# A change to a kernel

A Trainium2 kernel in Tile. Each change is traced through the code before it is run; then its result is given, and at the end why.

## The inputs

From the reference program:

~~~python
D_MODEL = 1024
BATCH = 1
SEQ = 1024
DEPTH = 1
DEC_BATCH = 8
DEC_SEQ = 8
PAST_LEN = 8192
PAGE_SIZE = 128
SGU_WIDTH = D_MODEL
SGU_GROUPS = 4
SGU_CHUNK = 128
MLSTM_WIDTH = D_MODEL
MLSTM_HEADS = 4
MLSTM_DK = MLSTM_WIDTH // MLSTM_HEADS
MLSTM_DV = MLSTM_WIDTH // MLSTM_HEADS
MLSTM_CHUNK = 128
POOL_WIDTH = D_MODEL
POOL_WINDOWS = (2, 4, 8, 16)
POOL_GROUPS = 4
POOL_BUF = 15
N_BRANCH = 3
EPS = 1e-6
IN_SIZES = (N_BRANCH * D_MODEL, SGU_WIDTH, SGU_WIDTH, SGU_WIDTH,
            MLSTM_WIDTH, MLSTM_WIDTH, MLSTM_WIDTH, MLSTM_WIDTH, MLSTM_WIDTH,
            MLSTM_HEADS, MLSTM_HEADS, POOL_WIDTH, POOL_WIDTH)
N_IN = sum(IN_SIZES)
kernel_name = "gated_sgu_mlstm_pool_decoder_step"
_first_inputs = setup_inputs
_narrow_inputs = setup_inputs
~~~

The reference program's inputs, by name, type and shape:

~~~text
x_prompt: float32 [1, 1024, 1024]
x_sample: float32 [8, 8, 1024]
c_prompt: float32 [1, 1024]
c_sample: float32 [8, 1024]
state_mlstm_C: float32 [1, 8, 4, 256, 256]
state_mlstm_n: float32 [1, 8, 4, 256]
state_mlstm_m: float32 [1, 8, 4]
state_pool: float32 [1, 8, 15, 1024]
w_mod: float32 [1, 1024, 3072]
b_mod: float32 [1, 3072]
norm_g: float32 [1, 1024]
w_in: float32 [1, 1024, 13320]
b_if: float32 [1, 8]
sgu_ln_g: float32 [1, 1024]
sgu_ln_b: float32 [1, 1024]
w_sgu: float32 [1, 4, 128, 128]
b_sgu: float32 [1, 4, 128]
mlstm_norm_g: float32 [1, 1024]
w_pool: float32 [1, 4, 256, 256]
pool_scale: float32 [1, 1024]
w_br_a: float32 [1, 1024, 1024]
w_br_b: float32 [1, 1024, 1024]
w_br_c: float32 [1, 1024, 1024]
w_out: float32 [1, 1024, 1024]
final_norm_g: float32 [1024]
~~~

## The kernel

This version passes the check below. Parts that the changes do not touch are left out, as marked.

~~~python
import numpy as np
import concourse.bacc as bacc
import concourse.bass as bass
import concourse.tile as tile
from concourse import mybir
from concourse.bass_utils import run_bass_kernel_spmd
F32 = mybir.dt.float32
F32R = mybir.dt.float32r
AF = mybir.ActivationFunctionType
ALU = mybir.AluOpType
PSUM = bass.MemoryType.PSUM
DRAM = bass.MemoryType.DRAM
D = 1024
TP = 1024
NB = 8
TS = 64
T = TP + TS
NH = 4
KT = 8
EPS = 1e-6
NEG = -1e30
GROUPS = ((0, 364), (364, 362), (726, 362))
# ... lines 23 to 27 left out
PW = 264
HT = 272
MG7 = 5
PACE = 1.5
class Stream:
# ... lines 33 to 41 left out
        self.live = 0
        self.units = 0
# ... lines 44 to 46 left out
    def add(self, src, cols=256, seven=False):
# ... lines 48 to 55 left out
    def raw(self, name):
        self.live += 1
        return self.kb.wraw.tile([128, 528], F32, tag="raw", name=self.kb.nm(name))
    def load(self):
        if self.nload >= len(self.loads):
            return
        p, q = self.loads[self.nload]
        t = p["raw"][q] = self.raw("raw")
        if p["seven"]:
            kh, f = ((0, 0), (0, 1), (1, 1), (1, 0))[q]
            self.kb.nc.sync.dma_start(t[:, :512], p["src"][kh, f])
        else:
            c = p["cols"]
            self.kb.nc.sync.dma_start(t[:, : 2 * c].rearrange("p (k c) -> p k c", c=c), p["src"][:, q * 2 : q * 2 + 2, :])
        self.nload += 1
    def fetch(self, want):
        while self.nload < min(want, len(self.loads)):
            if self.live >= self.RAW - 1 and self.nload >= self.steps[self.nprep][2]:
                p, j, _ = self.steps[self.nprep]
# ... lines 75 to 77 left out
    def flush(self):
        if self.pending is not None:
            lo, src, hi = self.pending
            self.pending = None
            self.kb.V.tensor_tensor(out=lo, in0=src, in1=hi.bitcast(F32), op=ALU.subtract)
    def step(self):
# ... lines 84 to 89 left out
        raw = p["raw"]
        n = 512 if p["seven"] else 2 * p["cols"]
        V = kb.V
# ... lines 93 to 110 left out
        hi, lo = (kb.wsp.tile([128, 528], F32R, tag="u", name=kb.nm(x))[:, :n] for x in ("whi", "wlo"))
# ... lines 112 to 124 left out
        if self.pending is not None and any(self.pending[0] is u[1] for u in p["u"][:n]):
            self.flush()
    def part(self, p, which, k, cols):
# ... lines 128 to 130 left out
    def used(self, p):
        self.units -= len(p["u"])
class Builder:
# ... lines 134 to 138 left out
        self.V = tc.nc.vector
        self.A = tc.nc.scalar
        self.G = tc.nc.gpsimd
        self.PE = tc.nc.tensor
        self.S = tc.nc.sync
        self.side = []
# ... lines 145 to 149 left out
    def nm(self, s):
        self.uid += 1
        return f"{s}_{self.uid}"
    def slot(self, shape, dt=F32, name="s"):
        n = int(np.prod(shape[1:]))
        assert n <= SW, shape
        t = self.slots.tile([128, SW], dt, tag="s", name=self.nm(name))
        v = t[: shape[0], :n]
        if len(shape) == 3:
            v = v.rearrange("p (a b) -> p a b", b=shape[2])
        elif len(shape) == 4:
            v = v.rearrange("p (a b c) -> p a b c", b=shape[2], c=shape[3])
        return v
    def ps(self):
        return self.psum.tile([128, 512], F32, tag="ps", name=self.nm("ps"))
    def const(self, shape, name, dt=F32):
        return self.consts.tile(shape, dt, name=name)
    def cload(self, key, shape=None, src=None):
        src = self.i[key] if src is None else src
        t = self.const(list(shape or src.shape), "c_" + key)
        self.S.dma_start(t, src)
        return t
    def split(self, src, hi, lo):
        self.A.copy(hi, src)
        self.V.tensor_tensor(out=lo, in0=src, in1=hi.bitcast(F32), op=ALU.subtract)
# ... lines 175 to 179 left out
        self.G.tensor_tensor(out=y, in0=x, in1=self.mhalf[:p, :n], op=ALU.pow)
    def rsqrt_end(self, y, x, t):
        self.V.scalar_tensor_tensor(out=t, in0=y, scalar=-0.5, in1=x, op0=ALU.mult, op1=ALU.mult)
        self.V.tensor_tensor(out=t, in0=t, in1=y, op=ALU.mult)
        self.V.scalar_tensor_tensor(out=y, in0=t, scalar=1.5, in1=y, op0=ALU.add, op1=ALU.mult)
    def tick(self, n=1):
        self.advance(self.side2)
        self.owed += n
        while self.owed >= 1:
            self.owed -= 1
            self.advance(self.side)
    @staticmethod
    def advance(lane):
        while lane:
            try:
                next(lane[0])
                return
            except StopIteration:
                lane.pop(0)
    def drain(self):
        while self.side or self.side2:
            self.advance(self.side)
            self.advance(self.side2)
    def prep_some(self, panel, u, total):
        self.st.flush()
        want = -(-NQ * (u + 2) // max(1, total - 1))
        nxt = self.st.queue.index(panel) + 1
        if nxt < len(self.st.queue):
# ... lines 208 to 217 stand in the diff
            fs = slice(f * 128, f * 128 + 128)
            trip = ((0, ah), (0, al), (1, ah))
            for j, (w, a) in enumerate(trip):
                self.PE.matmul(ps[:, :n], part(panel, w, k, fs), a[:, g0 : g0 + n],
                               start=(k == 0 and j == 0), stop=(k == nk - 1 and j == 2))
        if kouter:
            pss = [self.ps() for _ in units]
            for k in range(nk):
                if hook is not None:
                    hook(k)
                for (f, g), p in zip(units, pss):
                    mms(p, f, g, k)
                self.prep_some(panel, k, nk)
            self.st.used(panel)
            for (f, g), p in zip(units, pss):
                evac(f, g, p[:, : GROUPS[g][1]])
            return
        for u, (f, g) in enumerate(units):
            p = self.ps()
            for k in range(nk):
                mms(p, f, g, k)
                if k == nk // 2 - 1:
                    self.tick(self.pace / 2)
# ... lines 241 to 246 stand in the diff
        part = self.st.part
        cs = slice(0, cols)
        for u, t in enumerate(order):
            p = self.ps()
            if t < 8:
                ts = slice(t * 128, t * 128 + 128)
                for k in range(KT):
                    ah, al = acts[k]
                    for j, (a, w) in enumerate(((ah, 0), (ah, 1), (al, 0))):
                        self.PE.matmul(p[:, :cols], a[:, ts], part(panel, w, k, cs),
                                       start=(k == 0 and j == 0), stop=(k == KT - 1 and j == 2))
                    if k == 3:
                        self.tick(self.pace / 2)
                evac(t, p[:, :cols])
            else:
                for k in range(KT):
                    for j in range(2):
                        self.PE.matmul(p[:, :cols], stack[:, k, :], part(panel, j, k, cs),
                                       start=(k == 0 and j == 0), stop=(k == KT - 1 and j == 1))
                r = self.tmp.tile([64, PW], F32, tag="smp", name=self.nm("smp"), bufs=2)
                self.A.copy(r[:, :cols], p[64:128, :cols])
# ... lines 268 to 273 left out
    def seven(self, panel, B, evac, scale=None):
        V, A, PE, st = self.V, self.A, self.PE, self.st
# ... lines 276 to 280 left out
        cut = lambda n: bank[n][:, :, :HT]
        def temp(name):
            return self.tmp.tile([128, 2 * HT], F32, tag="tt", name=self.nm(name), bufs=5).rearrange("p (g n) -> p g n", g=2)
# ... lines 284 to 333 left out
            tc.tile_pool(name="wraw", bufs=Stream.RAW) as self.wraw,
            tc.tile_pool(name="wsp", bufs=2 * Stream.UNITS) as self.wsp,
            tc.tile_pool(name="tmp", bufs=3) as self.tmp,
            tc.tile_pool(name="slots", bufs=34) as self.slots,
# ... lines 338 to 343 left out
    def body(self):
        i = self.i
        self.st = st = Stream(self)
        pan = {}
# ... lines 348 to 363 left out
        self.pan = pan
        self.qd = self.dtile([8, 128, T], "qd")
# ... lines 366 to 378 left out
        self.gated = self.dtile([9, D], "gated")
        tc = self.tc
        with tc.tile_pool(name="psumA", bufs=8, space=PSUM) as self.psum:
            self.start()
        with tc.tile_pool(name="pairs", bufs=1, space=PSUM) as self.pairs:
            self.seven_panels()
        with tc.tile_pool(name="psumB", bufs=8, space=PSUM) as self.psum:
# ... lines 386 to 388 left out
    def start(self):
        i, V, A, G, PE, S = self.i, self.V, self.A, self.G, self.PE, self.S
        smp = slice(TP, T)
        bview = lambda ap: ap.rearrange("p (b j) -> p b j", j=8)
        bcol = lambda ap: ap.unsqueeze(2).to_broadcast([128, 8, 8])
        cnt = {}
# ... lines 395 to 416 stand in the diff
        G.memset(zero, 0.0)
        def keep_warm(n=4):
            p = self.ps()
            for _ in range(n):
                PE.matmul(p[:64, :64], zero, zero, start=True, stop=True)
        keep_warm(20)
        self.mhalf = self.const([128, 16], "mhalf")
# ... lines 424 to 437 stand in the diff
        rs = self.const([128, 9], "rs")
# ... lines 439 to 476 stand in the diff
                if n < 4:
                    V.tensor_scalar(am[:, k, :], v, bmod[:, 1, k : k + 1], ng[:, k : k + 1], ALU.add, ALU.mult)
                else:
# ... lines 480 to 510 stand in the diff
            if part == "high" and k == 0:
                sums.append([self.ps() for _ in range(6)])
            ah, al = xsp[k]
            for u in range(6):
                f, (g0, m) = u // 3, GROUPS[u % 3]
                fs = slice(f * 128, f * 128 + 128)
                for j, (ww, a) in enumerate(((1, al),) if part == "low" else ((1, ah), (0, ah))):
                    PE.matmul(sums[-1][u][:, :m], self.st.part(w, 1 - ww, k, fs), a[:, g0 : g0 + m],
# ... lines 519 to 563 stand in the diff
                    G.dma_start(self.b12d[k, j], t[:, 2 * HT :].bitcast(F32))
        def shift_split():
            self.scs2 = self.slot([128, KT, 64], F32R, name="scs2")
            V.tensor_copy(self.scs2, zero.unsqueeze(1).to_broadcast([128, KT, 64]))
            A.copy(self.scs2[:, :, 0:9], sm)
            V.tensor_tensor(out=self.scs2[:, :, 32:41], in0=sm, in1=self.scs2[:, :, 0:9].bitcast(F32), op=ALU.subtract)
        def shift_mm():
            w = (w0, w1)[nxt("sh")]
            p = self.ps()
            for k in range(KT):
                for j in range(2):
                    PE.matmul(p[:64, :256], self.scs2[:, k, :], self.st.part(w, j, k, slice(0, 256)),
                              start=(k == 0 and j == 0), stop=(k == KT - 1 and j == 1))
# ... lines 577 to 587 stand in the diff
        def raw_rows():
# ... lines 589 to 667 stand in the diff
        t2 = [t[:, half] for t in self.t2[j // 2]]
        self.split(b1, *t2)
        self.t4[j] = b0
        lo, up = slice(0, W), slice(W, T)
        both = lambda t, s: tuple(x[:, s] for x in t)
        self.B[1][j] = both(self.h[j], lo)
        self.B[2][j] = both(self.h[j + 4], lo)
        self.B[3][j] = both(self.h[j + 4], up)
        self.B[4][j] = both(self.h[j], up)
        self.B[5][j] = both(t13, lo)
        self.B[6][j] = tuple(t2)
        self.B[7][j] = both(t13, up)
        yield
    def put_t4(self, j):
        self.split(self.t4.pop(j), *self.B[4][j])
    def seven_panels(self):
        V, A, G, S = self.V, self.A, self.G, self.S
        W = 2 * HT
        view = lambda t: t.rearrange("p (g n) -> p g n", g=2)
        for nm_, n in self.SEVEN:
            if nm_ != "za":
                rows = {}
            def row(f, t, rows=rows):
# ... lines 691 to 697 left out
            def evac(f, t, src, nm_=nm_):
                d = row(f, t)
                if nm_ == "k":
                    if (f, t) == (0, 0):
                        A.mul(d, src, 0.0625)
                    else:
                        A.copy(d, src)
                    done(self.kd, f)
                elif nm_ == "u":
                    A.activation(d, src, AF.Gelu_apprx_tanh)
                elif nm_ == "mg":
                    A.activation(d, src, AF.Tanh, scale=0.5)
                    done(self.mgd, f)
                else:
                    x = self.tmp.tile([128, W], F32, tag="tt", name=self.nm("ev"), bufs=5)
                    x = view(x) if nm_ == "za" else d
                    A.activation(x, src, AF.Tanh, scale=0.5)
# ... lines 715 to 718 left out
            self.seven(self.pan[nm_, n], self.B, evac, 0.0625 if nm_ == "k" else None)
        for j in range(4):
            for m in range(2):
                S.dma_start(self.h[j][m][:, W:].bitcast(F32), self.b12d[j, m])
        self.hs = self.slot([128, KT, 128], F32R, name="hstack")
        for k in (4, 5, 6, 7, 0, 1, 2, 3):
            hh, hl = self.h[k]
# ... lines 726 to 781 stand in the diff
        self.w_sguT = self.slot([128, NH, 128], name="sgc")
        self.bsgu = self.slot([128, 8, 128], name="bsgu")
        S.dma_start(self.w_sguT, i["w_sguT"])
        self.w_sguS = self.cload("w_sguS")
        cm = self.slot([128, 128], name="keep")
        S.dma_start(cm, i["keep"])
        cms = self.slot([64, 64], name="keepS")
        S.dma_start(cms, i["keepS"])
        for j in range(2):
# ... lines 791 to 796 stand in the diff
        self.n0 = self.cload("state_nT")
        self.ngc = self.cload("mnorm_gT")
        self.psc = self.cload("pool_scaleT")
        self.invc = self.const([128, NH, 16], "invc")
        S.dma_start(self.invc, i["invcnt"].partition_broadcast(128))
        for g in range(NH):
# ... lines 803 to 807 left out
        self.drain()
        self.pool_branch()
        self.pace = PACE
        self.gsb = self.const([128, 9, 8], "gsb")
        for n in range(4):
            self.a_panel(self.pan["v", n], self.h, self.hs, self.evac_tok(n, self.vd, "copy"),
                         cols=264 if n == 0 else 256)
            if n == 0:
                self.side += [self.gen_gates(), self.gen_sgu(), self.gen_gate(), self.gen_sample(), self.gen_prompt()]
        for n in range(4):
            self.a_panel(self.pan["ob", n], self.h, self.hs, self.evac_tok(n, self.od, "tanh"))
        self.hs = None
    def evac_tok(self, n, dst, kind):
        V, A = self.V, self.A
        st = {}
        def evac(t, src):
# ... lines 824 to 846 left out
    def gen_sgu(self):
        i, V, A, G, PE, S = self.i, self.V, self.A, self.G, self.PE, self.S
# ... lines 849 to 854 left out
        rs = self.const([128, 9], "ln_rs")
        rt = self.const([128, 9], "ln_rt")
        def load(t):
            m = 128 if t < 8 else 64
            a = self.slot([128, D], name="va")
            S.dma_start(a[:m], self.vad[t * 128 : t * 128 + m])
            return a
# ... lines 862 to 887 left out
        def bias(t, s, b, p):
# ... lines 889 to 899 left out
        a, nxt = load(0), load(1)
# ... lines 901 to 908 left out
        for t in range(9):
# ... lines 910 to 929 left out
            a, nxt = nxt, after
# ... lines 931 to 933 left out
    def gen_gates(self):
        i, V, A, G, PE, S = self.i, self.V, self.A, self.G, self.PE, self.S
        row = lambda nm_: self.slot([NH, T], name=nm_)
# ... lines 937 to 940 left out
        for which, dst in ((0, ir), (1, fr)):
# ... lines 942 to 950 left out
        ab = row("ab")
        V.scalar_tensor_tensor(out=ab, in0=fr, scalar=-1.0, in1=fr, op0=ALU.mult, op1=ALU.max)
        A.activation(ab, ab, AF.Exp, scale=-1.0)
        yield
        A.activation(ab, ab, AF.Ln, bias=1.0)
        V.scalar_tensor_tensor(out=fr, in0=fr, scalar=0.0, in1=ab, op0=ALU.min, op1=ALU.subtract)
# ... lines 957 to 960 left out
        V.tensor_tensor(out=ir, in0=ir, in1=b, op=ALU.subtract)
# ... lines 962 to 965 left out
        mc = self.const([NH, 17], "mc")
# ... lines 967 to 989 left out
        V.tensor_tensor(out=dec, in0=mc[:, :16], in1=me, op=ALU.subtract)
        A.activation(dec, dec, AF.Exp)
        G.dma_start(self.decd, dec)
        V.tensor_tensor(out=mns, in0=me[:, 8:16], in1=b[:, TP + 7 : T : 8], op=ALU.add)
# ... lines 994 to 1001 left out
        V.tensor_tensor(out=b, in0=b, in1=m, op=ALU.add)
        A.activation(b, b, AF.Exp, scale=-1.0)
# ... lines 1004 to 1030 left out
    def pool_branch(self):
        i, V, A, G, S = self.i, self.V, self.A, self.G, self.S
# ... lines 1033 to 1035 left out
        for g in range(4):
# ... lines 1037 to 1042 left out
            def evac_p(f, gr, ps, g=g, pbs=pbs, pss=pss):
                g0, n = GROUPS[gr]
# ... lines 1045 to 1060 left out
            def gen_pool(g=g, w=w, pbs=pbs, pss=pss, wsl=wsl):
                pooled = {}
                gates = {}
                for f in range(2):
                    pb, sb = pbs[f], pss[f]
                    cur, cs = pb, sb
                    bufs = [self.slot([128, 16 + TP], name="pa") for _ in range(2 if w > 2 else 1)]
# ... lines 1068 to 1121 left out
    def merge_gates(self):
        V, A, G, S = self.V, self.A, self.G, self.S
# ... lines 1124 to 1144 left out
        self.acts[x] = []
        self.raws = []
# ... lines 1147 to 1156 left out
        lo = self.slot([128, T], F32R, name="ylo")
        raw = lo.bitcast(F32)
# ... lines 1159 to 1172 left out
        def hook(k):
            if k > 0:
                self.prep_load(x)
                if k > 1:
                    self.prep_split(x)
        return hook
    def lstm_tail(self, c, m, t1, st6, den, h0=0, nh=NH):
        V, G = self.V, self.G
        sm = self.tmp.tile([128, 8, NH], F32, tag="lsm", name=self.nm("lsm"), bufs=2)
# ... lines 1182 to 1184 left out
        r, v, rs, rt = (sm[:m, j, :nh] for j in range(4))
        V.tensor_tensor(out=r, in0=den[:m, :nh], in1=self.cols[:m, 1, c, h0 : h0 + nh], op=ALU.max)
        V.reciprocal(r, r)
        V.tensor_tensor(out=v, in0=r, in1=r, op=ALU.mult)
        V.tensor_tensor(out=v, in0=v, in1=mv[:m, :nh, 1], op=ALU.mult)
# ... lines 1190 to 1193 left out
        V.tensor_tensor(out=rs, in0=rs, in1=r, op=ALU.mult)
# ... lines 1195 to 1198 left out
        V, G, PE = self.V, self.G, self.PE
# ... lines 1200 to 1211 left out
        rb = self.slot([128, 2, NH, m], name="rb")
# ... lines 1213 to 1215 left out
    def gen_prompt(self):
        V, A, G, PE, S = self.V, self.A, self.G, self.PE, self.S
        C = [self.slot([128, 2, 2, 258], name="C") for _ in range(2)]
# ... lines 1219 to 1256 left out
            x["ps"] = self.ps()
# ... lines 1258 to 1270 left out
            V.tensor_tensor(out=E, in0=x["ps"][:, :256].rearrange("p (h t) -> p h t", t=128), in1=E, op=ALU.mult)
# ... lines 1272 to 1323 left out
        nxt = loads(0)
# ... lines 1325 to 1370 left out
    def gen_sample(self):
        i, V, A, G, PE, S = self.i, self.V, self.A, self.G, self.PE, self.S
        m, c, t0 = TS, 8, TP
# ... lines 1374 to 1376 left out
        rb = self.weights_rows(c, m, t0, self.masks)
# ... lines 1378 to 1382 left out
        V.tensor_tensor(out=rb[:m, 0], in0=rb[:m, 0], in1=self.masks.unsqueeze(1).to_broadcast([m, NH, m]), op=ALU.add)
# ... lines 1384 to 1394 left out
        V.tensor_tensor(out=E[:, 1], in0=p[:m, : NH * m].rearrange("p (h t) -> p h t", t=m), in1=E[:, 0], op=ALU.mult)
# ... lines 1396 to 1405 left out
        for j in range(2):
# ... lines 1407 to 1409 left out
            for h in range(2):
                A.activation(kw[:, 2 * j + h, :], p[:m, h * 256 : h * 256 + 256], AF.Copy,
                             scale=self.cols[:m, 2, c, 2 * j + h : 2 * j + h + 1])
# ... lines 1413 to 1421 left out
        t1 = self.slot([64, NH, 258], name="t1")
# ... lines 1423 to 1439 left out
        def load(n):
            if n >= 16:
                return
            h, b2 = divmod(n, 4)
            Ct = pair[n] = self.slot([128, 2, 2, 258], name="C0")
            for b in range(2):
                S.dma_start(Ct[:, b, :, 0:256], i["state_C"][2 * b2 + b, h].rearrange("(d p) e -> p d e", p=128))
            G.tensor_copy(Ct[:, :, :, 256], self.n0[:, h, 2 * b2 : 2 * b2 + 2, :])
            G.memset(Ct[:, :, :, 257:258], 0.0)
# ... lines 1449 to 1468 left out
            u = self.tmp.tile([64, PW], F32, tag="smp", name=self.nm("smp"), bufs=2)
# ... lines 1470 to 1515 left out
        t1 = t2
# ... lines 1517 to 1521 left out
    def finish(self):
        i, V, A, G, S = self.i, self.V, self.A, self.G, self.S
# ... lines 1524 to 1528 left out
        for xi, x in enumerate((2, 0, 1)):
            for n in range(4):
                mg = {}
                def load(f, x=x, xi=xi, n=n, mg=mg):
                    mg[f] = self.slot([128, T], name="mgr")
                    S.dma_start(mg[f], self.mgd[x * 8 + 2 * n + f])
                    if xi == 2:
                        merged[2 * n + f] = self.slot([128, T], F32R, name="merged")
                        S.dma_start(merged[2 * n + f].bitcast(F32), self.merd[2 * n + f])
                def evac(f, g, ps, x=x, xi=xi, n=n, mg=mg, load=load):
                    g0, w = GROUPS[g]
# ... lines 1540 to 1548 left out
                    elif xi == 2:
                        lo = merged[ft]
# ... lines 1551 to 1558 left out
                acts = self.acts[x]
                if n == 2 and xi == 0:
                    self.side2.append(self.prep_y(0))
                if n == 3 and xi == 1:
                    self.drain()
# ... lines 1564 to 1575 left out
        self.acts = None
        acts = [mh[k] for k in range(KT)]
# ... lines 1578 to 1614 left out
        order = (8, 0, 1, 2, 3, 4, 5, 6, 7)
        for n in range(4):
            cs = slice(n * 256, n * 256 + 256)
            def evac(t, src, n=n, cs=cs):
# ... lines 1619 to 1624 left out
                tt = self.tmp.tile([128, 2 * HT], F32, tag="tt", name=self.nm("tt"), bufs=5)
                V.tensor_tensor(out=tt[:m, :256], in0=gt[:m, cs], in1=src, op=ALU.mult)
                V.tensor_tensor(out=x, in0=x, in1=tt[:m, :256], op=ALU.add)
                t2 = self.tmp.tile([128, 2 * HT], F32, tag="tt", name=self.nm("tt"), bufs=5)
                A.activation(t2[:m, :256], x, AF.Square, accum_out=ssq[:m, t, n : n + 1])
                if n == 3:
                    if t != order[0] and not last:
                        final(order[order.index(t) - 1], 1)
                    final(t, 0)
                G.tensor_tensor(out=x, in0=x, in1=fg[:m, cs], op=ALU.mult)
            self.a_panel(self.pan["out", n], acts, mstack, evac, order=order if n == 3 else range(9))
        final(order[-1], 1)
# ... lines 1637 to 1639 left out
_n = 0
for _name, _c0, _cnt in _BLOCKS:
    _PANEL[_name] = _n
    _n += _cnt
Builder.PANEL = _PANEL
Builder.SEVEN = tuple((b, n) for b in ("k", "zb", "zc") for n in range(4)) + tuple(
# ... lines 1646 to 1656 stand in the diff
    f = np.float32
    L = {}
    tok = np.concatenate([a["x_prompt"][0], a["x_sample"].reshape(TS, D)], 0)
    L["x_tok"] = tok
    L["xT"] = tok.T.reshape(8, 128, T)
    c = np.concatenate([a["c_prompt"], a["c_sample"]], 0)
    L["cT"] = c.T.reshape(8, 128, 9).transpose(1, 0, 2)
    wm = a["w_mod"][0]
    sel = np.zeros((64, 9), f)
    sel[np.arange(9), np.arange(9)] = 1.0
    sel[32 + np.arange(9), np.arange(9)] = 1.0
    L["sel"] = sel
    def panels(w):
        n = w.shape[1] // 256
        return w.reshape(8, 128, n, 256).transpose(2, 1, 0, 3)
# ... lines 1672 to 1678 stand in the diff
    L["w_in"] = panels(np.concatenate([wi[:, c0 : c0 + 256 * n] for _, c0, n in _BLOCKS], 1))
    c0 = {b: c for b, c, _ in _BLOCKS}
    w7 = np.concatenate([wi[:, c0[b] : c0[b] + 1024] for b in ("k", "zb", "zc", "u", "za")]
                        + [wi[:, : 256 * MG7]], 1)
    L["w_in7"] = w7.reshape(2, 4, 128, 20 + MG7, 2, 128).transpose(3, 0, 4, 2, 1, 5).reshape(20 + MG7, 2, 2, 128, 512)
    v0 = np.concatenate([wi[:, 8192:8448], wi[:, 11264:11272]], 1)
    L["w_v0"] = v0.reshape(8, 128, 264).transpose(1, 0, 2)
    L["w_br"] = np.concatenate([panels(a[n][0]) for n in ("w_br_a", "w_br_b", "w_br_c")], 0)
    L["w_out"] = panels(a["w_out"][0])
# ... lines 1688 to 1726 left out
    L = _layout(inputs)
# ... lines 1728 to 1751 left out
~~~

## The check

Each version is built for the chip and then run in the instruction-level simulator with its race detector on. The run must end, and the outputs must be finite and agree with the reference within bounds. A version can fail by a data race, a semaphore race, a deadlock, NaN or inf, wrong values, a read of memory that it has not written, or a refusal by the build. The simulator fills memory that was never written with NaN and refuses most reads of bytes that still belong to an earlier tile. Tile gives a tile its slot at its first write; tiles of one tag take their slots in the order in which the code first writes them, while other ready work may be reordered; a deadlock over slots is found when the kernel is built. The race detector takes semaphore waits and drains, with what follows from them, as order. Queue order serves between TensorE's matmuls and transposes, except in the row-tile case below; on another engine it does not order a compute instruction's write after an earlier compute instruction's read, whatever the distance. It also counts as data races, when nothing orders them, two engines on one PSUM bank and 32-partition quadrant, reads included; two matmuls from different row tiles of one tiling mode into one bank and quadrant; and two Pool instructions in which different Q7 cores both read or both write the same 16 partitions, the cores being counted from each operand's start partition. A wait on an engine's compute instruction covers its earlier compute instructions. Most reads of SBUF or PSUM bytes last written under another tensor's name are refused, padding included.

## Change 1, to the kernel above

~~~diff
--- before.py
+++ after.py
@@ -208,10 +208,10 @@
             p = self.st.queue[nxt]
             while len(p["u"]) < min(NQ, want) and self.st.units < self.st.UNITS:
                 self.st.step()
-    def b_panel(self, panel, acts, evac, nk=KT, kouter=False, hook=None):
+    def b_panel(self, panel, acts, evac, nk=KT, kouter=False, hook=None, order=(0, 1, 2, 3, 4, 5)):
         self.st.need(panel)
         part = self.st.part
-        units = [(f, g) for f in range(2) for g in range(3)]
+        units = [divmod(u, 3) for u in order]
         def mms(ps, f, g, k):
             g0, n = GROUPS[g]
             ah, al = acts[k]
@@ -241,6 +241,8 @@
             evac(f, g, p[:, : GROUPS[g][1]])
             self.prep_some(panel, u, len(units))
             self.tick(self.pace / 2)
+            if hook is not None:
+                hook(u)
         self.st.used(panel)
     def a_panel(self, panel, acts, stack, evac, cols=256, order=range(9)):
         self.st.need(panel)
@@ -395,22 +397,20 @@
         def nxt(key):
             cnt[key] = cnt.get(key, 0) + 1
             return cnt[key] - 1
-        raws, wsp, pmod, xs, xsp = {}, {}, {}, {}, {}
+        raws, xs, sqs, xsp = {}, {}, {}, {}
+        self.xs = xs
         panels = (4, 5, 6, 7, 0, 1, 2, 3)
         def mod_load():
             n = nxt("ml")
             raws[n] = [self.slot([128, 4, 256], name="ss") for _ in range(2)]
-            m = 4 if n else 2
-            for j in range(0, KT, m):
-                S.dma_start(raws[n][j // 4][:, j % 4 : j % 4 + m], i["w_mod"][panels[n]][:, j : j + m, :])
+            for j in range(2):
+                S.dma_start(raws[n][j], i["w_mod"][panels[n]][:, 4 * j : 4 * j + 4, :])
         def x_load():
             k = nxt("xl")
             xs[k] = self.slot([128, T], name="x")
             S.dma_start(xs[k], i["xT"][k])
-        cT = self.slot([128, KT, 9], name="cT")
+        cT = self.const([128, KT, 9], "cT")
         S.dma_start(cT, i["cT"])
-        mod_load()
-        sel = self.cload("sel")
         bmod = self.cload("bmodT")
         ng = self.cload("norm_gT")
         zero = self.zero = self.const([128, 64], "zero")
@@ -424,14 +424,11 @@
         G.memset(self.mhalf, -0.5)
         ones = self.const([128, 1], "ones")
         G.memset(ones, 1.0)
-        self.scs = self.slot([128, KT, 64], F32R, name="scs")
-        V.tensor_copy(self.scs, zero.unsqueeze(1).to_broadcast([128, KT, 64]))
-        sc = self.const([128, KT, 9], "sc")
+        sc = self.sc = self.const([128, KT, 9], "sc")
         A.activation(sc, cT, AF.Tanh, scale=0.5)
         V.scalar_tensor_tensor(out=sc, in0=sc, scalar=1.0, in1=cT, op0=ALU.add, op1=ALU.mult)
         V.tensor_scalar(sc, sc, 0.5, None, ALU.mult)
-        A.copy(self.scs[:, :, 0:9], sc)
-        V.tensor_tensor(out=self.scs[:, :, 32:41], in0=sc, in1=self.scs[:, :, 0:9].bitcast(F32), op=ALU.subtract)
+        V.tensor_scalar(bmod[:, 1, :], bmod[:, 1, :], 1.0, None, ALU.add)
         am = self.const([128, KT, 9], "am")
         sm = self.const([128, KT, 9], "sm")
         acc = []
@@ -439,38 +436,15 @@
         w0, w1 = self.pan["q", 0], self.pan["q", 1]
         sums, rows, turned, sw, rb = [], [], [], [], []
         self.h = []
-        def mod_split():
-            n, j = divmod(nxt("ms"), 2)
-            raw = raws[n][j]
-            hi = self.slot([128, 4, 256], F32R, name="ssh")
-            lo = self.slot([128, 4, 256], F32R, name="ssl")
-            m = 4 if n else 2
-            for q in range(0, 4, m):
-                self.split(*(x[:, q : q + m] for x in (raw, hi, lo)))
-            wsp.setdefault(n, []).append((hi, lo))
-            if j:
-                raws.pop(n)
-        def mod_mul():
+        def mod():
             n = nxt("mm")
-            p = pmod[n] = self.ps()
-            w = wsp.pop(n)
-            for kk in range(KT):
-                for j in range(2):
-                    PE.matmul(p[:64, :256], self.scs[:, kk, :], w[kk // 4][j][:, kk % 4, :],
-                              start=(kk == 0 and j == 0), stop=(kk == KT - 1 and j == 1))
-        def mod_copy():
-            n = nxt("mc")
-            t = self.tmp.tile([64, PW], F32, tag="smp", name=self.nm("smp"), bufs=2)
-            A.copy(t[:, :256], pmod[n][:64, :256])
-            pmod[n] = t
-        def mod_turn():
-            n = nxt("mt")
-            t = pmod.pop(n)
+            raw = raws.pop(n)
             p = self.ps()
-            if n == 0:
-                V.tensor_scalar(bmod[:, 1, :], bmod[:, 1, :], 1.0, None, ALU.add)
             for j in range(2):
-                PE.matmul(p[:, j * 16 : j * 16 + 9], t[:, j * 128 : j * 128 + 128], sel, start=True, stop=True)
+                v = p[:, j * 16 : j * 16 + 9]
+                for kk in range(KT):
+                    PE.matmul(v, raw[kk // 4][:, kk % 4, j * 128 : j * 128 + 128], sc[:, kk, :], start=(kk == 0),
+                              stop=(kk == KT - 1))
             for j in range(2):
                 k = 2 * (n % 4) + j
                 v = p[:, j * 16 : j * 16 + 9]
@@ -480,31 +454,33 @@
                     V.tensor_scalar(sm[:, k, :], v, bmod[:, 0, k : k + 1], None, ALU.add)
         def square():
             k = nxt("sq")
+            sqs[k] = self.slot([128, T], name="sq")
+            A.activation(sqs[k], xs[k], AF.Square)
+        def square_sum():
+            k = nxt("us")
+            sq = sqs.pop(k)
             if k == 0:
-                acc.append(self.slot([128, T], name="acc"))
-                A.activation(acc[0], xs[k], AF.Square)
-            else:
-                sq = self.slot([128, T], name="sq")
-                A.activation(sq, xs[k], AF.Square)
-                G.tensor_tensor(out=acc[0], in0=acc[0], in1=sq, op=ALU.add)
-        def x_scale(on_act):
-            k = nxt("xa")
-            x = xs[k]
-            V.tensor_tensor(out=bview(x[:, smp]), in0=bview(x[:, smp]), in1=bcol(am[:, k, 1:9]), op=ALU.mult)
-            if on_act:
-                A.activation(x[:, :TP], x[:, :TP], AF.Copy, scale=am[:, k, 0:1])
-            else:
-                V.tensor_scalar(x[:, :TP], x[:, :TP], am[:, k, 0:1], None, ALU.mult)
+                acc.append(self.ps())
+            for t in range(9):
+                m = 128 if t < 8 else 64
+                PE.matmul(acc[0][:m, t : t + 1], sq[:, t * 128 : t * 128 + m], ones, start=(k == 0 and t == 0),
+                          stop=(k == KT - 1), skip_group_check=True)
         def x_high():
             k = nxt("xh")
+            x = xs[k]
             hi = self.slot([128, T], F32R, name="xhi")
-            A.copy(hi, xs[k])
+            A.activation(hi[:, :TP], x[:, :TP], AF.Copy, scale=am[:, k, 0:1])
+            V.tensor_tensor(out=bview(x[:, smp]), in0=bview(x[:, smp]), in1=bcol(am[:, k, 1:9]), op=ALU.mult)
+            A.copy(hi[:, smp], x[:, smp])
             xsp[k] = [hi, None]
         def x_low():
             k = nxt("xlo")
-            lo = self.slot([128, T], F32R, name="xlo")
-            V.tensor_tensor(out=lo, in0=xs[k], in1=xsp[k][0].bitcast(F32), op=ALU.subtract)
-            xsp[k][1] = lo
+            x = xs[k]
+            hi = xsp[k][0]
+            lo = xsp[k][1] = self.slot([128, T], F32R, name="xlo")
+            V.scalar_tensor_tensor(out=lo[:, :TP], in0=x[:, :TP], scalar=am[:, k, 0:1], in1=hi[:, :TP].bitcast(F32),
+                                   op0=ALU.mult, op1=ALU.subtract)
+            V.tensor_tensor(out=lo[:, smp], in0=x[:, smp], in1=hi[:, smp].bitcast(F32), op=ALU.subtract)
         def mms(part):
             n = nxt(part)
             w, k = (w0, w1)[n // KT], n % KT
@@ -519,45 +495,42 @@
                               start=(k == 0 and part == "high" and j == 0), stop=(k == KT - 1 and part == "low"))
             if n >= KT and part == "low":
                 xsp[k] = None
-            if n == KT - 1 and part == "low":
-                self.st.units -= 4
-        def rms_sum():
-            p = self.ps()
-            for t in range(9):
-                m = 128 if t < 8 else 64
-                PE.matmul(p[:m, t : t + 1], acc[0][:, t * 128 : t * 128 + m], ones, start=True, stop=True)
+        def rms():
+            p = acc.pop()
             ms = self.const([128, 9], "ms")
             rt = self.const([128, 9], "rt")
             V.memset(ms, 1.0)
             V.tensor_scalar(ms[:, :8], p[:, :8], 1.0 / D, EPS, ALU.mult, ALU.add)
             V.tensor_scalar(ms[:64, 8:9], p[:64, 8:9], 1.0 / D, EPS, ALU.mult, ALU.add)
             self.rsqrt(rs, ms, rt)
-            acc.clear()
+            rb.append(self.slot([128, T], name="rb"))
         def rms_rows():
-            rb.append(self.slot([128, T], name="rb"))
-            for b in range(3):
-                p = self.ps()
-                n = 0
-                for t in range(4 * b, min(9, 4 * b + 4)):
-                    m = 128 if t < 8 else 64
-                    PE.matmul(p[:, n : n + m], rs[:m, t : t + 1].to_broadcast([m, 128]), self.ident[:m, :m],
-                              start=True, stop=True)
-                    n += m
-                A.copy(rb[0][:, b * 512 : b * 512 + n], p[:, :n])
-        def h_scale(eng):
-            x = xs[nxt("hs")]
-            eng.tensor_tensor(out=x, in0=x, in1=rb[0], op=ALU.mult)
+            b = nxt("rr")
+            t0, t1 = ((0, 4), (4, 9))[b]
+            ps = [self.ps() for _ in range(-(-(t1 - t0) // 4))]
+            for t in range(t0, t1):
+                m = 128 if t < 8 else 64
+                o = (t - t0) % 4 * 128
+                PE.matmul(ps[(t - t0) // 4][:, o : o + m], rs[:m, t : t + 1].to_broadcast([m, 128]), self.ident[:m, :m],
+                          start=True, stop=True)
+            for q, p in enumerate(ps):
+                o = (t0 + 4 * q) * 128
+                n = min(t1 * 128, o + 512, T) - o
+                A.copy(rb[0][:, o : o + n], p[:, :n])
+        def h_scale():
+            k = nxt("hs")
+            x = xs[k]
+            V.scalar_tensor_tensor(out=x[:, :TP], in0=x[:, :TP], scalar=am[:, k, 0:1], in1=rb[0][:, :TP], op0=ALU.mult,
+                                   op1=ALU.mult)
+            V.tensor_tensor(out=x[:, smp], in0=x[:, smp], in1=rb[0][:, smp], op=ALU.mult)
+            V.tensor_tensor(out=bview(x[:, smp]), in0=bview(x[:, smp]), in1=bcol(sm[:, k, 1:9]), op=ALU.add)
         def h_make():
             k = nxt("hm")
-            x = xs.pop(k)
-            V.tensor_tensor(out=bview(x[:, smp]), in0=bview(x[:, smp]), in1=bcol(sm[:, k, 1:9]), op=ALU.add)
+            x = xs[k]
             hh = self.slot([128, T], F32R, name="hhi")
             hl = self.slot([128, T], F32R, name="hlo")
-            A.activation(hh[:, :TP], x[:, :TP], AF.Identity, bias=sm[:, k, 0:1])
-            A.copy(hh[:, smp], x[:, smp])
-            V.scalar_tensor_tensor(out=hl[:, :TP], in0=x[:, :TP], scalar=sm[:, k, 0:1], in1=hh[:, :TP].bitcast(F32),
-                                   op0=ALU.add, op1=ALU.subtract)
-            V.tensor_tensor(out=hl[:, smp], in0=x[:, smp], in1=hh[:, smp].bitcast(F32), op=ALU.subtract)
+            A.activation(x[:, :TP], x[:, :TP], AF.Identity, bias=sm[:, k, 0:1])
+            self.split(x, hh, hl)
             self.h.append((hh, hl))
             if k < 4:
                 for j, t in enumerate((hh, hl)):
@@ -577,11 +550,12 @@
             t = self.tmp.tile([64, PW], F32, tag="smp", name=self.nm("smp"), bufs=2)
             A.copy(t[:, :256], p[:64, :256])
             turned.append(t)
+            self.st.units -= 4
         def shift_turn():
             t = turned.pop(0)
             p = self.ps()
             for j in range(2):
-                PE.matmul(p[:, j * 16 : j * 16 + 9], t[:, j * 128 : j * 128 + 128], sel, start=True, stop=True)
+                PE.matmul(p[:, j * 16 : j * 16 + 9], t[:, j * 128 : j * 128 + 128], self.sel, start=True, stop=True)
             r = self.tmp.tile([128, 2, 9], F32, tag="sw", name=self.nm("sw"), bufs=2)
             V.tensor_copy(r, p[:, 0:32].rearrange("p (f x) -> p f x", x=16)[:, :, 0:9])
             sw.append(r)
@@ -589,79 +563,73 @@
             r = [self.slot([128, T], name="row") for _ in range(2)]
             for u in range(6):
                 f, (g0, n) = u // 3, GROUPS[u % 3]
-                if u % 2:
-                    V.tensor_copy(r[f][:, g0 : g0 + n], sums[-1][u][:, :n])
+                d = r[f][:, g0 : g0 + n]
+                if rows:
+                    V.tensor_tensor(out=d, in0=sums[-1][u][:, :n], in1=rb[0][:, g0 : g0 + n], op=ALU.mult)
+                elif u % 2:
+                    V.tensor_copy(d, sums[-1][u][:, :n])
                 else:
-                    A.copy(r[f][:, g0 : g0 + n], sums[-1][u][:, :n])
+                    A.copy(d, sums[-1][u][:, :n])
             rows.append(r)
         def finish_rows(n):
-            for f in range(2):
-                G.tensor_tensor(out=rows[n][f], in0=rows[n][f], in1=rb[0], op=ALU.mult)
+            shift_turn()
             yield
             for f in range(2):
                 r = rows[n][f]
+                if n == 0:
+                    V.tensor_tensor(out=r, in0=r, in1=rb[0], op=ALU.mult)
                 A.activation(r[:, :TP], r[:, :TP], AF.Identity, bias=sw[n][:, f, 0:1])
                 V.tensor_tensor(out=bview(r[:, smp]), in0=bview(r[:, smp]), in1=bcol(sw[n][:, f, 1:9]), op=ALU.add)
                 G.dma_start(self.qd[2 * n + f], r)
                 yield
             rows[n] = None
-            if n:
+            if n == 0:
                 self.scs2 = None
                 rb.clear()
-        def late_const():
-            self.ident = self.cload("ident")
         ops = {
-            "1": mod_load, "2": x_load, "3": self.st.load, "4": late_const,
-            "w": keep_warm, "S": mod_split, "M": mod_mul, "C": mod_copy, "T": mod_turn,
-            "Q": square, "A": lambda: x_scale(True), "V": lambda: x_scale(False), "H": x_high, "L": x_low,
-            "W": self.st.step, "P": lambda: mms("high"), "R": lambda: mms("low"),
-            "e": rms_sum, "f": rms_rows, "v": lambda: h_scale(V), "g": lambda: h_scale(G), "m": h_make,
-            "z": shift_split, "s": shift_mm, "t": shift_turn, "r": raw_rows,
+            "1": mod_load, "2": x_load, "3": self.st.load, "w": keep_warm, "M": mod, "Q": square, "U": square_sum,
+            "H": x_high, "L": x_low, "W": self.st.step, "P": lambda: mms("high"), "R": lambda: mms("low"),
+            "e": rms, "f": rms_rows, "v": h_scale, "m": h_make, "z": shift_split, "s": shift_mm, "r": raw_rows,
         }
         self.st.ahead = 1
-        for what in (self.PLAN_0 + self.PLAN_1).replace(" ", ""):
+        for n, what in enumerate((self.PLAN_0 + self.PLAN_1).replace(" ", "")):
             ops[what]()
+            if n == 5:
+                self.sel = self.cload("sel")
+                self.ident = self.cload("ident")
         self.st.ahead = 3
-        self.st.used(w1)
         self.st.defer = True
-        self.side = [finish_rows(0), finish_rows(1), self.gen_factors(0), self.gen_factors(1)]
         self.B = {n: [None] * 4 for n in range(1, 8)}
         self.t2 = {}
         self.t4 = {}
+        self.side = [finish_rows(0), finish_rows(1)] + [self.gen_factors(j) for j in range(4)]
         self.pace = 2
         self.b_panel(self.pan["q", 2], self.h, self.evac_rows(2, self.qd))
-        self.drain()
-        def hook(k):
-            for j in range(2):
-                if k == j + 1:
-                    self.put_t4(j)
-            if k in (1, 3):
-                self.side = [self.gen_factors(2 + k // 2)]
-            self.tick(2)
-            if k in (5, 6):
-                self.put_t4(k - 3)
-        self.b_panel(self.pan["q", 3], self.h, self.evac_rows(3, self.qd), kouter=True, hook=hook)
-        self.drain()
+        while len(self.side) > 2:
+            self.advance(self.side)
+        def hook(u):
+            if u == 2:
+                self.drain()
+            if u > 3:
+                for j in range(2):
+                    self.put_t4(2 * u - 8 + j)
+        self.b_panel(self.pan["q", 3], self.h, self.evac_rows(3, self.qd), hook=hook, order=(2, 1, 0, 5, 4, 3))
+        self.xs = None
         self.pace = 1
     def gen_factors(self, j):
         V, A = self.V, self.A
         W = 2 * HT
-        ab = []
-        for k in (j, j + 4):
-            hh, hl = self.h[k]
-            t = self.slot([128, T], name="fac")
-            V.tensor_tensor(out=t, in0=hh.bitcast(F32), in1=hl.bitcast(F32), op=ALU.add)
-            ab.append(t)
-            yield
-        a, b = ab
+        a, b = self.xs.pop(j), self.xs.pop(j + 4)
         a0, a1, b0, b1 = a[:, :W], a[:, W:], b[:, :W], b[:, W:]
         V.tensor_tensor(out=a0, in0=a1, in1=a0, op=ALU.subtract)
         V.tensor_tensor(out=a1, in0=b1, in1=a1, op=ALU.subtract)
+        yield
         V.tensor_tensor(out=b1, in0=b1, in1=a0, op=ALU.subtract)
         V.tensor_tensor(out=b0, in0=b0, in1=b1, op=ALU.subtract)
         yield
         t13 = [self.slot([128, T], F32R, name="t13") for _ in range(2)]
         self.split(a, *t13)
+        yield
         if j % 2 == 0:
             self.t2[j // 2] = [self.slot([128, T], F32R, name="t2") for _ in range(2)]
         half = slice((j % 2) * W, (j % 2) * W + W)
@@ -726,56 +694,49 @@
             A.copy(self.hs[:, k, 0:64], hh[:, TP:T].bitcast(F32))
             G.tensor_copy(self.hs[:, k, 64:128], hl[:, TP:T].bitcast(F32))
         self.B = None
-    def evac_rows(self, n, dst, scale=None):
+    def evac_rows(self, n, dst):
         st = {}
         def evac(f, g, ps):
             g0, w = GROUPS[g]
-            if g == 0:
-                st[f] = self.slot([128, T], name="row")
-            if scale is None:
-                self.A.copy(st[f][:, g0 : g0 + w], ps)
-            else:
-                self.A.mul(st[f][:, g0 : g0 + w], ps, scale)
-            if g == 2:
-                self.G.dma_start(dst[2 * n + f], st.pop(f))
+            if f not in st:
+                st[f] = [self.slot([128, T], name="row"), 0]
+            self.A.copy(st[f][0][:, g0 : g0 + w], ps)
+            st[f][1] += 1
+            if st[f][1] == 3:
+                self.G.dma_start(dst[2 * n + f], st.pop(f)[0])
         return evac
     def gen_gate(self):
         i, V, S, PE = self.i, self.V, self.S, self.PE
         row = self.slot([9, D], name="gate")
-        bm = self.slot([9, D], name="bgate")
-        S.dma_start(bm, i["bmodg"].partition_broadcast(9))
+        ga = self.const([128, KT, 9], "ga")
         def load(n):
             if n == 4:
                 return None
-            w = []
+            w = [self.slot([128, 4, 256], name="wg") for _ in range(2)]
             for j in range(2):
-                raw = self.slot([128, 4, 256], name="wg")
-                S.dma_start(raw, i["w_mod"][8 + n][:, j * 4 : j * 4 + 4, :])
-                w.append([raw, None, None])
+                S.dma_start(w[j], i["w_mod"][8 + n][:, j * 4 : j * 4 + 4, :])
             return w
         nxt = load(0)
         yield
         for n in range(4):
-            w = nxt
+            w, nxt = nxt, load(n + 1)
+            p = self.ps()
             for j in range(2):
-                w[j][1:] = [self.slot([128, 4, 256], F32R, name="wgs") for _ in range(2)]
-                self.split(*w[j])
+                for k in range(KT):
+                    PE.matmul(p[:, j * 16 : j * 16 + 9], w[k // 4][:, k % 4, j * 128 : j * 128 + 128], self.sc[:, k, :],
+                              start=(k == 0), stop=(k == KT - 1))
                 yield
-            nxt = load(n + 1)
+            for j in range(2):
+                V.tensor_scalar(ga[:, 2 * n + j, :], p[:, j * 16 : j * 16 + 9], self.bmodg[:, 2 * n + j : 2 * n + j + 1], 0.5,
+                                ALU.add, ALU.mult)
+        yield
+        for b in range(2):
+            p = self.ps()
+            for k in range(4):
+                PE.transpose(p[:9, k * 128 : k * 128 + 128], ga[:, 4 * b + k, :], self.ident)
+            V.tensor_copy(row[:, 512 * b : 512 * b + 512], p[:9, :512])
             yield
-            p = self.ps()
-            for k in range(KT):
-                for j in (1, 2):
-                    PE.matmul(p[:64, :256], self.scs[:, k, :], w[k // 4][j][:, k % 4, :],
-                              start=(k == 0 and j == 1), stop=(k == KT - 1 and j == 2))
-            r = row[:, n * 256 : n * 256 + 256]
-            self.A.copy(r, p[32:41, :256])
-            V.tensor_tensor(out=r, in0=r, in1=p[0:9, :256], op=ALU.add)
-            V.tensor_tensor(out=r, in0=r, in1=bm[:, n * 256 : n * 256 + 256], op=ALU.add)
-            yield
-        V.tensor_scalar(row, row, 0.5, None, ALU.mult)
         self.G.dma_start(self.gated, row)
-        self.scs = None
         yield
     def inputs_of_mixers(self):
         i, V, A, G, S = self.i, self.V, self.A, self.G, self.S
@@ -791,6 +752,7 @@
             S.dma_start(self.bsgu.rearrange("p (g j) t -> p g j t", j=2)[:, :, j, :], i["b_sgu"].partition_broadcast(128))
         self.maskp = self.cload("maskp")
         self.masks = self.cload("masks")
+        self.bmodg = self.cload("bmodgT")
         self.bmask = self.cload("bmask")
         self.bif = self.cload("b_ifT")
         self.sm0 = self.cload("state_mT")
@@ -1646,11 +1608,10 @@
     (b, n) for n in range(4) for b in ("u", "za")) + tuple(("mg", n) for n in range(MG7))
 Builder.PANEL7 = {b: 4 * n for n, b in enumerate(("k", "zb", "zc", "u", "za", "mg"))}
 Builder.PLAN_0 = (
-    "wSS3w21M2W2CT1QVwSH4SL2wPQMV2Q1CWTHR21VSPHLSPMQ3Q2RVHLRLCTPVWSRHL23SPWQQMC3RVTHAHLLwPRQV3H"
-    "LPSSRPR1WS3"
+    "1223w 1223QQwMHHWLLw 1223UUQQMPHHWPLLRR 1223UUQQMPHHWPLLRR 13UUQQMPHHWPLLRR 13UUWPPRRe"
 )
 Builder.PLAN_1 = (
-    "rW13SeSM1CPP3MS3PCfRTSgMCgPWSvRgTMgCRTvRTPzmWRmsmgPmPWmWgPRRmtms3R3WmW3tr"
+    "r13WMfPR fW13MPRvm PRvmWPRvmM 33PRvm33PRvmMzs PRvmWWPRvmsWW vmr"
 )
 def _layout(x):
     a = {k: np.asarray(v) for k, v in x.items()}
@@ -1672,7 +1633,7 @@
     L["w_mod"] = panels(wm)
     bm = a["b_mod"][0]
     L["bmodT"] = bm[:2048].reshape(2, 8, 128).transpose(2, 0, 1)
-    L["bmodg"] = bm[2048:]
+    L["bmodgT"] = bm[2048:].reshape(8, 128).T
     feat = lambda v: v.reshape(8, 128).T
     L["norm_gT"] = feat(a["norm_g"][0])
     wi = a["w_in"][0]
~~~

### Trace

**1. The diff, hunk by hunk.**
- `b_panel`: gains `order`, `units = [divmod(u, 3) ...]`, and a `hook(u)` call in the plain path.
- Head of `start`: `cT` moves from slot to const, `scs` goes, `self.sc` and `self.xs` appear, and `sel`/`ident` load after op 5.
- `mod`: replaces four ops with fp32 matmuls of raw weights by `sc`.
- `square`/`square_sum`: sums accumulate in one PSUM tile `acc`.
- `x_high`/`x_low`: scale by `am` on the fly.
- `rms`, `rms_rows` (two calls), `h_scale`, `h_make`: x becomes h in place.
- `shift_mm` takes `units -= 4`; `shift_turn` moves into `finish_rows`.
- `raw_rows` multiplies the second panel by `rb`.
- q2/q3 scheduling and `gen_factors` take h from `xs`.
- `evac_rows` counts pieces; `gen_gate` is rewritten; new input `bmodgT`; new plans.

**2. Plan counts.** `1`: 6 + 2 = 8. `2`: 8. `M`: 4 + 4 = 8. `Q`, `U`, `H`, `L`: 8 each. `P` and `R`: 8 + 8 each. `v`, `m`: 8. `r`: 2, `s`: 2, `f`: 2, `e`: 1. `3`: 12, `W`: 12. No removed letter remains in either string.

**3. Producers before consumers.** M number n writes columns 2(n % 4) and 2(n % 4)+1, of `am` for n < 4 and of `sm` after that. M0 precedes H0 and H1, and M3 precedes H6 and H7. M4 and M5 come before v0 to v2, M6 before v3, M7 before v5; `z` reads all of `sm` right after M7. P on panel w0 at k needs step k//2+1: step 1 sits in segment 2, P0 in segment 3; steps 4 and 5 precede P6. For w1, steps 5 to 8 all precede their k. Each load precedes its W (load 7, W6, W7, load 8, W8). All ordered.

**4. Does dropping the early `units -= 4` overrun `wsp`?** The old plan also ran eight steps before its first `s`, which reads w0, so 16 tiles were already live there. The new plan has eight steps, `s`, two more, `s`, two more. The real tile load does not grow, and the two decrements in `shift_mm` equal the removed R decrement plus `used(w1)`.

**5. Slots, tag "s", 34.**
- Segment 2 ends with raw1 2, x 4, sq 2, xsp 4 = 12.
- Segment 5 ends at 28. Segment 6 loads 2 (30), and UU frees 2 (28).
- PLAN_1: `r` 30, `1` 32, M 30, `rb` 31, R frees a pair 29, `1` 31, M 29. From there each R/m pair balances.
- The end holds x 8, h 16, rows 4, rb = 29. Peak 32, which fits.

**6. Slots in q2 and q3.** `pace = 2` gives 12 advances in q2: three for each `finish_rows`, four for factor 0, two for factor 1. The `while` loop finishes factor 1 and takes factor 2's first step. In q3, factor 2's fourth step has h 16, t13 6, t2 4, t4 holders 2, x pairs 4, row 1 = 33. Factor 3's t13 step comes after the first row was sent: h 16, t13 6, t2 4, holders 3, pair 2, plus 2 = 33. After `drain()` there are 32, plus the f=1 row = 33. No slot cycle.

**7. `put_t4` overwrites `h[j][:, 544:]`; are later reads of it left?** Order (2,1,0,5,4,3) ends with (1,2), (1,1), (1,0). Groups 1 and 2 span 364 to 1088; group 0 stops at 364. Hook 4 runs after unit (1,1), so only columns below 364 remain. Hook 4 takes j = 0, 1 and hook 5 takes 2, 3; `drain()` at hook 2 has filled `t4`. The saved copy in `b12d` was written in `h_make`.

**8. PSUM.** `acc` holds one bank from U0 to `e`, the sums six, M one: 8 of 8. After `r`, the second sums take six and the second `f` two tiles: 8. Each release precedes the next need in code order.

**9. Does `acc` add correctly?** Only k=0, t=0 has `start`, with m=128 covering all four quadrants. The Trainium skill's PSUM page says the first matmul clears bits over the whole 2 KiB bank in the quadrants written, and a matmul without the flag overwrites where the bit is clear. So t=1..8 overwrite at k=0 and add afterwards; t=8 uses partitions 0–63 of column 8. Other matmuls use other banks. The reads `p[:, :8]` and `p[:64, 8:9]` match what was written. `skip_group_check=True` reads as the switch for such a group; no printed line shows its definition.

**10. `mod`.** The j=0 group is complete before j=1's `start` clears bits; data stays. Output [128, 9] at columns 0 and 16 is read by VectorE. Operands are fp32 on both sides, K=128, M=128. `bmod[:, 1]` is raised by 1 once, earlier.

**11. Arithmetic in place.** Q reads x before H touches it. H scales only the sample columns; L subtracts hi from x·am. `h_scale` gives x·am·rb for prompt columns and x·rb (am already in) plus `sm` for samples; `h_make` adds the prompt bias and splits. x then equals h, which is what the old factor code rebuilt as hi + lo. All L ops precede the first v.

**12. rows.** The first `r` copies and `finish_rows(0)` multiplies by `rb`; the second `r` sees `rows` nonempty and multiplies at once. `rb.clear()` comes after both. `turned` holds two "smp" tiles with bufs 2, and `mod_copy` no longer takes any. `rms_rows`: widths 512; then 512 and 64 at offset 1024. All 1088 columns are written.

**13. `gen_gate`.** Feature 128(2n+j)+p matches `bmodgT[p, 2n+j]`. (p + b)·0.5 equals the old result. Four fp32 transposes fill `p[:9, :512]`; the copy reads exactly that. `ident` is 128×128 F32 and const; `bmodgT` loads in `inputs_of_mixers`, before the generator is queued. `evac_rows` sends after three pieces in any order.

**14. Space and hidden callers.** Consts grow by 288 + 288 + 32 = 608 bytes per partition; the total cannot be formed, as pool lines are left out. Other `b_panel` calls with a hook are also left out; those hooks previously ran only with `kouter`.

**15. Weighing.** No fault was found. The riskiest access is the `put_t4` write into `h` while q3 still runs, closed by `order=(2, 1, 0, 5, 4, 3)` with `if u > 3`. Unseen space is the residual doubt. The forecast is that the version passes.

Verdict before the run: it passes the check (chance of passing: 83 in 100).

### Result

The version passed the check. It also gave the right result on a Trainium2 chip.

## Why change 1 passed

A near version deadlocked:

~~~text
DeadlockException: Deadlock detected!
Tile t13_194_1430 (needed by I-1432, InstTensorCopy from kernel.py::173) is waiting for a slot of tag 's' of pool 'slots' (bufs=34); all of that tag's slots are held by hhi_102_782, hhi_104_810, hhi_108_842, hhi_113_893, hhi_117_925, hhi_123_993, hhi_129_1027, hhi_137_1062, hlo_103_783, hlo_105_811, hlo_109_843, hlo_114_894, hlo_118_926, hlo_124_994, hlo_130_1028, hlo_138_1063, row_174_1338, row_187_1386, scs_2_170, t13_166_1251, t13_167_1252, t13_171_1303, t13_172_1304, t13_182_1353, t13_183_1354, t2_168_1268, t2_169_1269, t2_185_1370, t2_186_1371, x_12_207, x_27_266, x_28_268, x_48_378, x_49 [cut]
[cut]
~~~

From that version to this one (the hunks that bear on the fault; 3 others are left out):

~~~diff
--- before.py
+++ after.py
@@ -425,7 +425,5 @@
         ones = self.const([128, 1], "ones")
         G.memset(ones, 1.0)
-        self.scs = self.slot([128, KT, 64], F32R, name="scs")
-        V.tensor_copy(self.scs, zero.unsqueeze(1).to_broadcast([128, KT, 64]))
-        sc = self.const([128, KT, 9], "sc")
+        sc = self.sc = self.const([128, KT, 9], "sc")
         A.activation(sc, cT, AF.Tanh, scale=0.5)
         V.scalar_tensor_tensor(out=sc, in0=sc, scalar=1.0, in1=cT, op0=ALU.add, op1=ALU.mult)
@@ -614,10 +609,10 @@
             self.advance(self.side)
         def hook(u):
-            if u == 3:
+            if u == 2:
                 self.drain()
             if u > 3:
                 for j in range(2):
                     self.put_t4(2 * u - 8 + j)
-        self.b_panel(self.pan["q", 3], self.h, self.evac_rows(3, self.qd), hook=hook, order=(2, 5, 1, 4, 0, 3))
+        self.b_panel(self.pan["q", 3], self.h, self.evac_rows(3, self.qd), hook=hook, order=(2, 1, 0, 5, 4, 3))
         self.xs = None
         self.pace = 1
@@ -714,38 +709,33 @@
         i, V, S, PE = self.i, self.V, self.S, self.PE
         row = self.slot([9, D], name="gate")
-        bm = self.slot([9, D], name="bgate")
-        S.dma_start(bm, i["bmodg"].partition_broadcast(9))
+        ga = self.const([128, KT, 9], "ga")
         def load(n):
             if n == 4:
                 return None
-            w = []
+            w = [self.slot([128, 4, 256], name="wg") for _ in range(2)]
             for j in range(2):
-                raw = self.slot([128, 4, 256], name="wg")
-                S.dma_start(raw, i["w_mod"][8 + n][:, j * 4 : j * 4 + 4, :])
-                w.append([raw, None, None])
+                S.dma_start(w[j], i["w_mod"][8 + n][:, j * 4 : j * 4 + 4, :])
             return w
         nxt = load(0)
         yield
         for n in range(4):
-            w = nxt
+            w, nxt = nxt, load(n + 1)
+            p = self.ps()
             for j in range(2):
-                w[j][1:] = [self.slot([128, 4, 256], F32R, name="wgs") for _ in range(2)]
-                self.split(*w[j])
+                for k in range(KT):
+                    PE.matmul(p[:, j * 16 : j * 16 + 9], w[k // 4][:, k % 4, j * 128 : j * 128 + 128], self.sc[:, k, :],
+                              start=(k == 0), stop=(k == KT - 1))
                 yield
-            nxt = load(n + 1)
+            for j in range(2):
+                V.tensor_scalar(ga[:, 2 * n + j, :], p[:, j * 16 : j * 16 + 9], self.bmodg[:, 2 * n + j : 2 * n + j + 1], 0.5,
+                                ALU.add, ALU.mult)
+        yield
+        for b in range(2):
+            p = self.ps()
+            for k in range(4):
+                PE.transpose(p[:9, k * 128 : k * 128 + 128], ga[:, 4 * b + k, :], self.ident)
+            V.tensor_copy(row[:, 512 * b : 512 * b + 512], p[:9, :512])
             yield
-            p = self.ps()
-            for k in range(KT):
-                for j in (1, 2):
-                    PE.matmul(p[:64, :256], self.scs[:, k, :], w[k // 4][j][:, k % 4, :],
-                              start=(k == 0 and j == 1), stop=(k == KT - 1 and j == 2))
-            r = row[:, n * 256 : n * 256 + 256]
-            self.A.copy(r, p[32:41, :256])
-            V.tensor_tensor(out=r, in0=r, in1=p[0:9, :256], op=ALU.add)
-            V.tensor_tensor(out=r, in0=r, in1=bm[:, n * 256 : n * 256 + 256], op=ALU.add)
-            yield
-        V.tensor_scalar(row, row, 0.5, None, ALU.mult)
         self.G.dma_start(self.gated, row)
-        self.scs = None
         yield
     def inputs_of_mixers(self):
~~~

The tightest printed point in the panel-q3 overlap is tag 's', with `bufs=34`. When factor 3 reaches `t13 = [self.slot(...) for _ in range(2)]`, 31 slots must be held: 16 hhi/hlo, 6 t13, 4 t2, 3 saved `b` tiles for `t4`, and factor 3's own pair. The two new tiles make 33.

The near version's message shows the same 31 (x_12, x_27, x_28, x_48, x_49 are the last five) plus `scs_2_170` and two rows. That is 34, so `t13_194` gets no slot.

Its `order=(2, 5, 1, 4, 0, 3)` starts a row for both f values in the first two units. The f=0 row is sent only after the fifth unit, and in code order, which `tc.manual_schedule()` keeps on each engine, that follows the waiting write, so the cycle cannot open. The numbers in the names place both rows in q3: `nm` counts up, and row_174 and row_187 come after t13_172, factor 1's, which the `while` loop writes after q2's last unit.

Here `order=(2, 1, 0, 5, 4, 3)` sends row f=0 in unit index 2, before that unit's closing tick reaches factor 3's t13. `scs` no longer takes a slot, because `gen_gate` reads the const `sc`. By count, dropping `scs` alone would still need 35, while the new order alone would need 34; neither was run.

The rule is from the code and message: 34 slots, freed after the last reader. `put_t4` stays safe because only group 0, columns below 364, remains when it runs.

The trace in hindsight. The forecast was right. Step 6 decided it: it counted factor 3's t13 step at 33 and placed it after the first row was sent. One number there is false: at factor 2's fourth step, "x pairs 4, row 1 = 33". Factor 2's `a` was last read by the split one step earlier, so three x tiles remain besides the two holders, and the required total is 32. The near message's five x tiles agree with that release. Step 14 on const space and hidden hook callers and the `used(w1)` equality in step 4 rested on left-out lines, the remark in step 9 on `skip_group_check` on no printed line. The pass settles these for the build and the simulator; the correct chip result supports the accumulation in `acc`.

To carry over. When the order of output units changes beside work sharing one slot tag, count the tiles held at each new first write, including partly filled rows whose last piece is written later in code order and any long-lived tile waiting for a late reader.
